# A change to a kernel

A Trainium2 kernel in raw Bass. Each change is traced through the code before it is run; then its result is given, and at the end why.

## The inputs

From the reference program:

~~~python
D_MODEL = 2048
BATCH = 1
SEQ = 256
DEPTH = 1
N_META = 16
CONV_W = D_MODEL // 2
N_CONV_GROUPS = 16
CONV_K = 3
RWKV_W = D_MODEL // 2
HEAD_N = 64
N_RWKV_HEADS = RWKV_W // HEAD_N
DECAY_LORA = 96
AAA_LORA = 96
GATE_LORA = 256
D_FF = 5632
FFN_K = 3
RMS_EPS = 1e-6
GN_EPS = 64e-5
DECAY_SCALE = math.exp(-0.5)
CONV_COLS = 3 * CONV_W
RWKV_COLS = 3 * RWKV_W + DECAY_LORA + AAA_LORA + GATE_LORA
IN_COLS = CONV_COLS + RWKV_COLS
N_MIXERS = 4
HEAD_DIM = 64
N_HEADS = D_MODEL // HEAD_DIM
N_KV_HEADS = N_HEADS // 4
GQA_GROUP = N_HEADS // N_KV_HEADS
WINDOW = 128
Q_BLOCK = 128
DIFF_HEADS = D_MODEL // (2 * HEAD_DIM)
DIFF_V_DIM = 2 * HEAD_DIM
HGRN_HEAD_DIM = 128
HGRN_HEADS = D_MODEL // HGRN_HEAD_DIM
HGRN_CHUNK = 64
IDX_HEADS = 16
IDX_DIM = 64
TOPK_MAX = 256
CONV_WIDTH = 3
NUM_BUCKETS = 32
MAX_DISTANCE = 128
N_SWA = len(range(0, DEPTH, N_MIXERS))
N_DIFF = len(range(1, DEPTH, N_MIXERS))
N_HGRN = len(range(2, DEPTH, N_MIXERS))
SWA_IN = sum(SWA_SPLITS)
def setup_inputs(seed=0):
    out = dict(first_inputs(seed))
    for name, value in second_inputs(seed + 1).items():
        if name != "x":
            out[name + "_2"] = value
    return out
def setup_inputs(seed=0):
    import zlib
    import numpy as np
    out = dict(_drawn_inputs(seed))
    spreads = {}
    factors = {'w_decay_up': 8.0, 'k_k': 7.489, 'ln_x_b': 3.223, 'swa_sinks_2': 5.346}
    for name, (base, spread) in spreads.items():
        noise = np.random.default_rng([zlib.crc32(name.encode()), seed]).standard_normal(out[name].shape)
        drawn = base * np.exp(spread * noise) if base else spread * noise
        out[name] = __import__('jax').numpy.asarray(drawn.astype(out[name].dtype))
    for name, factor in factors.items():
        out[name] = (out[name] * factor).astype(out[name].dtype)
    return out
~~~

## The kernel

This version passes the check below. Parts that the changes do not touch are left out, as marked.

~~~python
import math
from contextlib import ExitStack
import numpy as np
import concourse.bass as bass
from concourse import mybir
F32 = mybir.dt.float32
F32R = mybir.dt.float32r
ALU = mybir.AluOpType
ACT = mybir.ActivationFunctionType
P = 128
D = 2048
KT = D // P
SEQ = 256
# ... lines 14 to 17 left out
RW = D // 2
# ... lines 19 to 21 left out
N_HEADS = 32
QB = 128
# ... lines 24 to 31 left out
PROJECTIONS = [("w_in", 13, 8), ("w_out", 4, 8), ("gate_up", 22, 8), ("down", 4, 22),
               ("in2", 6, 8), ("out2", 4, 8), ("up2", 22, 8), ("down2", 4, 22)]
FIRST, GROUPS, CHUNKS = {}, {}, {}
_n = 0
for _name, _g, _c in PROJECTIONS:
    FIRST[_name], GROUPS[_name], CHUNKS[_name] = _n, _g, _c
    _n += _g * _c
N_CHUNKS = _n
RING = 4
# ... lines 41 to 66 left out
FIRST_FILL = 7 * 8
# ... lines 68 to 81 left out
WEAVE_FIRST = FIRST["in2"] + 24
# ... lines 83 to 103 left out
def program(nc, d):
    with ExitStack() as ctx:
# ... lines 106 to 119 left out
        wh = persistent("wh", [P, RING, 2, 512], F32R)
        wl = persistent("wl", [P, RING, 2, 512], F32R)
        vec = persistent("vec", [P, N_VEC])
        ident = persistent("ident", [P, P])
        ones = persistent("ones", [P, P])
        bones = persistent("bones", [P, P])
        rstd = persistent("rstd", [P, L])
        rstd_post = persistent("rstd_post", [P, L])
        LENT = base[0] - 4 * L
        sq = persistent("sq", [P, 2, L])
        sq_sum = persistent("sq_sum", [P, L])
        sq_last = persistent("sq_last", [P, 4, L])
        root = at("root", [P, L], F32, base[0] - 4 * L)
        eps = persistent("eps", [P, 1])
        gn_eps = persistent("gn_eps", [P, 8])
        squares = persistent("squares", [P, 2, 4])
# ... lines 136 to 141 stand in the diff
        h = region("h", [P, KT, L], 0)
        xx = region("xx", [P, 2, KT, L], 17408, F32R)
        xh, xl = xx[:, 0], xx[:, 1]
        x2 = region("x2", [P, KT, 2, SEQ], 17408, F32R)
        second = region("second", [P, 4, SEQ], 34816)
        z = region("z", [P, 28, L + 1], 52224)
        ych = region("ych", [P, RT, LG], 82816, F32R)
        ycl = region("ycl", [P, RT, LG], 91072, F32R)
        cum = region("cum", [P, RT, L], 99328)
        pe1 = region("pe1", [P, RT, C + 1], 108032)
        pinv = region("pinv", [P, RT, C], 110112)
# ... lines 153 to 203 left out
        acth, actl = act2[:, :, 0], act2[:, :, 1]
        mixf = region("mixf", [P, KT, SEQ], 52224)
        ht = region("ht", [P, 2, D], 17408)
        gain = region("gain", [P, D], 33792)
        ft = region("ft", [P, 2, D], 52224)
        spent = at("spent", [P, 512], F32, LENT)
# ... lines 210 to 213 left out
        bias = region("bias", [P, N_HEADS, SEQ], 80896)
# ... lines 215 to 228 left out
        ps = ctx.enter_context(nc.psum_tensor("ps", [P, 8, 512], F32))
        landed = [sem(f"landed{i}") for i in range(RING)]
        high_ready, low_ready, chunk_used = sem("high_ready"), sem("low_ready"), sem("chunk_used")
# ... lines 232 to 241 left out
        column_ready, row_done, row_again = sem("column_ready"), sem("row_done"), sem("row_again")
# ... lines 243 to 250 left out
        stored, second_ready = sem("stored"), sem("second_ready")
        ht_ready, gain_landed, half_done = sem("ht_ready"), sem("gain_landed"), sem("half_done")
        squared, partial_ready, spread_root, spread_ready = (sem("squared"), sem("partial_ready"), sem("spread_root"),
                                                             sem("spread_ready"))
        ft_ready, out_ready = sem("ft_ready"), sem("out_ready")
# ... lines 256 to 301 left out
            if name in OUTPUTS:
                return [(0, 0, 0, n)]
            first = min(n, 512 - n)
            return [(0, n, 0, first)] + ([(1, n, first, n - first)] if first < n else [])
        def x_halves(name):
            if name == "up2":
                return x2[:, :, 0], x2[:, :, 1]
            if name == "gate_up":
                return xh[:, :, TG:L], xl[:, :, TG:L]
            return xh, xl
        def token_parts(name):
# ... lines 313 to 322 stand in the diff
        Z_BANK = [7] * LAST + [5]
        SPREAD_BANK = [7] * LAST + [5]
        TA = T0[LAST - 1]
        TILE_HALF = [slice(0, 4), slice(4, 8)]
        def level(c, l):
            return sum(LEVELS[:c]) + l + 1
        def inner(c, l):
            return sum(LEVELS[:c]) - c + l
        def turned_level(c, l):
            return sum(LEVELS[:c]) - c + l + 1
        def not_last(c, l):
# ... lines 334 to 342 left out
        HEAD_ROWS = [slice(0, HEAD), slice(HEAD, P)]
        block = ctx.enter_context(nc.Block())
        @block.sync
        def _(sp):
            def tiles_in(j):
                sp.dma_start(h[:, 2 * j:2 * j + 2, :], d["ht"][:, 2 * j:2 * j + 2, :]).then_inc(h_landed[j], 16)
            constants = [(ones, "ones", consts), (table, "table", consts), (onehot, "onehot", consts),
                         (maskrow, "maskrow", consts), (ident, "ident", consts), (bones, "bones", consts),
# ... lines 351 to 353 left out
            for name, groups, chunks in PROJECTIONS:
                weights = d[name]
                first = FIRST[name]
                if first == 0:
                    for j in range(RING):
                        if j == 1:
                            sp.wait_ge(h_landed[0], 16)
                        if j >= 2:
                            sp.wait_ge(landed[j - 2], 16)
                        if j == 0:
                            sp.dma_start(raw[:, 0, 0], weights[0, :, 0]).then_inc(half_landed, 16)
                            sp.dma_start(raw[:, 0, 1], weights[0, :, 1]).then_inc(landed[0], 16)
                            continue
                        sp.dma_start(raw[:, j], weights[j]).then_inc(landed[j], 16)
                        tiles_in(j)
                    later = constants
                    for n in range(RING, 4 * RING):
                        sp.wait_ge(low_ready, n - RING + 1)
                        sp.dma_start(raw[:, n % RING], weights[n]).then_inc(landed[n % RING], 16)
                        if n < 2 * RING:
                            tiles_in(n)
                            continue
                        for dst, src, sem_of in later[0:2]:
                            sp.dma_start(dst[:], d[src]).then_inc(sem_of, 16)
                        later = later[2:]
                        if n == 3 * RING - 1:
                            sp.dma_start(vec[:, KT:N_VEC], d["vec"][:, KT:N_VEC]).then_inc(vec_rest, 16)
                start = 4 if first == 0 else 0
                with sp.Fori(start, groups * chunks // RING) as i:
                    for j in range(RING):
                        sp.wait_ge(low_ready, i * RING + (first + j - RING + 1))
                        sp.dma_start(raw[:, j], weights[i * RING + j]).then_inc(landed[j], 16)
# ... lines 386 to 392 stand in the diff
            pool.wait_ge(z_edge_zero, 1)
            pool.memset(gn_eps[:], GN_EPS).then_inc(eps_ready, 1)
            pool.wait_ge(eps_ready, 1)
            pool.memset(eps[:], RMS_EPS).then_inc(eps_ready, 1)
            pool.memset(sq_last[:, 0, 0:P], 1.0).then_inc(spare_ready, 1)
            pool.memset(z[:, 2:4, 1:TR + 1], 0.0).then_inc(z_edge_zero, 1)
            pool.memset(z[:, 12:20, 1:TR + 1], 0.0).then_inc(z_edge_zero, 1)
            pool.wait_ge(eps_ready, 2)
            for s, (name, n) in enumerate(SUMS):
                q0 = SQ0[name]
                def add(k, slot):
                    pool.wait_ge(sq_ready, q0 + k + 1)
                    pool.wait_ge(sq_added, q0 + k)
                    pool.tensor_tensor(sq_sum[:, 0:n], sq_sum[:, 0:n], sq[:, slot, 0:n], ALU.add).then_inc(sq_added, 1)
# ... lines 407 to 442 left out
        def _(act):
            def high(n, slot):
                if not isinstance(n, int):
                    act.wait_ge(landed[slot], (n - slot) * (16 // RING) + 16)
                    act.wait_ge(chunk_used, n - (RING - 1))
                else:
                    act.wait_ge(landed[slot], 16 * (n // RING + 1))
                    if n >= RING:
                        act.wait_ge(chunk_used, n - RING + 1)
                act.activation(wh[:, slot], raw[:, slot], ACT.Copy).then_inc(high_ready, 1)
            def highs(first, count, slot=0):
                if isinstance(first, int):
                    count = clamp(first, count)
                for c in range(count):
                    high(first + c, (slot + c) % RING)
            def clamp(first, count):
                return max(0, min(count, N_CHUNKS - first))
            def square(src, index, n):
                if index >= 2:
                    act.wait_ge(sq_added, index - 1)
                act.activation(sq[:, index % 2, 0:n], src, ACT.Square).then_inc(sq_ready, 1)
            def take_root(name):
                act.wait_ge(ss_done, SUM[name] + 1)
                if name in OUTPUTS:
                    n = TOKENS[name]
                    b, _, m = token_parts(name)[-1]
                    act.activation(root_column[0:m, 0:b + 1], ps[0:m, 0:b + 1, 0], ACT.Sqrt, scale=1.0 / D,
                                   bias=eps[0:m, 0:1]).then_inc(root_ready, 1)
                    highs(kept(name), 1, kept(name) % RING)
                    act.wait_ge(row_again, OUTPUTS.index(name) + 1)
                    act.activation(rstd_post[:, 0:n], ps[:, 2, 0:n], ACT.Copy).then_inc(rstd_ready, 1)
                    return
                for b, col, t, n in sum_parts(name):
                    last = act.activation(root[:, t:t + n], ps[:, b, col:col + n], ACT.Sqrt, scale=1.0 / D, bias=eps[:, 0:1])
                last.then_inc(root_ready, 1)
            def x_tile(name, k, t0, gain):
                n = TOKENS[name]
                act.activation(x_halves(name)[0][:, k, 0:n], h[:, k, t0:t0 + n], ACT.Copy, scale=vcol(gain, k)).then_inc(x_high, 1)
                if FIRST[name]:
                    square(h[:, k, t0:t0 + n], SQ0[name] + k, n)
            def opening(name, tile):
                first = FIRST[name]
                for c in range(8):
# ... lines 486 to 488 left out
                    if c == 0 and first == 0:
                        act.wait_ge(half_landed, 16)
                        act.activation(wh[:, 0, 0], raw[:, 0, 0], ACT.Copy).then_inc(half_high, 1)
                    if c == 1 and first == 0:
                        act.activation(wh[:, 1, 1], raw[:, 1, 1], ACT.Copy).then_inc(high_ready, 1)
# ... lines 494 to 500 left out
                    if c == 0:
                        act.wait_ge(landed[0], 16)
                        act.activation(wh[:, 0, 1], raw[:, 0, 1], ACT.Copy).then_inc(high_ready, 1)
                        act.wait_ge(landed[1], 16)
                        act.activation(wh[:, 1, 0], raw[:, 1, 0], ACT.Copy).then_inc(half_high, 1)
# ... lines 506 to 520 left out
            def mix_group(name, g, src, n):
                if g == 3:
                    x = OUTPUTS.index(name)
                    for k in range(4):
                        if k < 3:
                            act.wait_ge(tile_done, 3 * x + k + 1)
                        else:
                            act.wait_ge(chunk_used, FIRST[name] + 4 * CHUNKS[name])
                        if k < 2:
                            square(ps[:, 4 + k, 0:n], SQ0[name] + KT - 4 + k, n)
                        else:
                            act.activation(sq_last[:, k - 2, 0:n], ps[:, 4 + k, 0:n], ACT.Square).then_inc(last_sq, 1)
                    return
                if name in WIDE:
                    b = 4 * (g % 2)
                    act.wait_ge(chunk_used, FIRST[name] + (g + 1) * CHUNKS[name])
                    act.activation(second[:], ps[:, b:b + 4, SEQ:2 * SEQ], ACT.Copy).then_inc(second_ready, 1)
# ... lines 538 to 541 left out
                for k in range(4 * g, 4 * g + 4):
                    act.activation(src[:, k, :], src[:, k, :], ACT.Copy, scale=vcol(POST_GAIN[name], k)).then_inc(gained, 1)
            def kept(name):
                return min(FIRST[name] + 4 * CHUNKS[name] + RING - 1, N_CHUNKS)
            def plain(name, evacuate, skipped=0, stops={}, ahead=0, late=0):
                first, per = FIRST[name], CHUNKS[name]
                for g in range(skipped, GROUPS[name]):
                    start = first + g * per + RING
                    count = clamp(start, per)
# ... lines 551 to 554 left out
                    if name in OUTPUTS and g == GROUPS[name] - 1:
                        count = min(count, per - 1)
                        act.activation(warmed[:, 2 + OUTPUTS.index(name):3 + OUTPUTS.index(name)], eps[:], ACT.Sqrt)
# ... lines 558 to 569 left out
            def more(first, count):
                slot = first % RING
                with act.Fori(0, count // RING) as i:
                    highs(i * RING + first, RING, slot)
                highs(first + count // RING * RING, count % RING, slot)
            act.dma_start(h[:, 0:2, :], d["ht"][:, 0:2, :]).then_inc(h_landed[0], 16)
            act.dma_start(vec[:, 0:KT], d["vec"][:, 0:KT]).then_inc(vec_landed, 16)
            act.wait_ge(eps_ready, 2)
            act.activation(warmed[:, 1:2], eps[:], ACT.Sqrt)
# ... lines 579 to 600 left out
            def lengths(half):
                act.wait_ge(pre_pe, 5 + half)
                act.activation(rkr[:, TILE_HALF[half]], ps[:, 4:8, 0:L], ACT.Sqrt).then_inc(pre_act, 1)
# ... lines 604 to 613 left out
            act.activation(rkr[:], kn[:], ACT.Square).then_inc(pre_act, 1)
# ... lines 615 to 620 left out
            def decays(c):
# ... lines 622 to 625 left out
                act.activation(pe1[:, :, 1:n + 1], cum[:, :, t0:t0 + n], ACT.Exp, scale=-DECAY_SCALE).then_inc(exp_ready, 1)
                act.activation(pinv[:, :, 0:n], cum[:, :, t0:t0 + n], ACT.Exp, scale=DECAY_SCALE).then_inc(exp_ready, 1)
# ... lines 628 to 631 left out
            def conv_high(half):
                act.wait_ge(yv_ready, half + 1)
                act.activation(ych[:, TILE_HALF[half]], bg[:], ACT.Copy).then_inc(y_high, 1)
# ... lines 635 to 639 left out
            def squares_of_y(c):
                n, t0 = CHUNK_LENGTHS[c], T0[c]
                act.wait_ge(y_ready, c + 1)
                act.activation(ysq[c][:, :, 0:n], kn[:, :, t0:t0 + n], ACT.Square).then_inc(ysq_ready, 1)
            def spread_of_y(c):
                n = CHUNK_LENGTHS[c]
                act.wait_ge(spread_done, c + 1)
                act.activation(ysq[c][:, :, 0:n], bank(SPREAD_BANK[c])[:, :, 0:n], ACT.Sqrt, scale=1.0 / HEAD,
                               bias=gn_eps[:, 0:1]).then_inc(yroot_ready, 1)
            def gates(half):
                act.wait_ge(bk_ready, 2 * N_RC)
                for f in range(4 * half, 4 * half + 4):
                    act.wait_ge(gate_done, f + 1)
                    act.activation(gate[:, f], ps[:, f % 4, 0:LG], ACT.Copy)
                    act.activation(gatew[:, f], ps[:, f % 4, 0:LG], ACT.Copy, scale=vcol("ln_w", f)).then_inc(gate_read, 1)
                    if f == 5:
                        conv_high(1)
            for c in range(N_RC):
# ... lines 658 to 660 left out
                act.activation(vb[:], bank(4), ACT.Copy).then_inc(vb_ready, 1)
                if c < LAST:
                    act.wait_ge(b_turned, c + 1)
                    act.activation(bt[:], bank(5), ACT.Copy).then_inc(bt_ready, 1)
                refill(SLOT[c, "turn"])
                for l in range(1, LEVELS[c]):
                    act.wait_ge(q_done, inner(c, l))
                    act.activation(qb[:], bank(4), ACT.Copy).then_inc(q_ready, 1)
                    if l == 1 and c < LAST:
                        decays(c + 1)
                    if l == 2 and c < LAST:
                        act.wait_ge(k_turned, c + 1)
                        act.activation(kt[:], bank(5), ACT.Copy).then_inc(kt_ready, 1)
# ... lines 674 to 681 left out
                    if l == LEVELS[c] - 1:
                        act.wait_ge(z_done, c + 1)
                        act.activation(zb[:], bank(Z_BANK[c]), ACT.Copy).then_inc(zb_ready, 1)
                    refill(SLOT[c, f"J{l}"])
                act.wait_ge(u_done, c + 1)
                act.activation(ub[:], bank(5), ACT.Copy).then_inc(u_ready, 1)
                refill(SLOT[c, "update"])
                act.wait_ge(y_done, c + 1)
                if c == LAST:
                    act.activation(by_half(ysq[c][:, :, 0:n]), halves(6)[:, :, :, 0:n], ACT.Square).then_inc(ysq_ready, 1)
                act.activation(by_half(kn[:, :, t0:t0 + n]), halves(6)[:, :, :, 0:n], ACT.Copy).then_inc(y_ready, 1)
# ... lines 693 to 697 left out
            act.activation(yrh[:, :, 0:TA - TG], yg[:, :, 0:TA - TG], ACT.Copy).then_inc(y_high, 1)
# ... lines 699 to 701 left out
            act.activation(yrh[:, :, TA - TG:LG], yg[:, :, TA - TG:LG], ACT.Copy).then_inc(y_high, 1)
            act.dma_start(h[:], d["ht"]).then_inc(h_again, 16)
            plain("w_out", lambda g: mix_group("w_out", g, mix, LG), ahead=4, late=4)
            take_root("w_out")
            def residual_tile(name, k, t0, gain, base):
                act.wait_ge(h_ready, base + k + 1)
                x_tile(name, k, t0, gain)
            def feed_forward(name, block2):
                first = FIRST[name]
# ... lines 711 to 716 left out
                def activated(p):
                    act.wait_ge(av_ready, p + P0 + 1)
                    act.activation(acth[:, bass.ds(p * 4, 4), :], av[:], ACT.Copy).then_inc(act_high, 1)
                def low_halves(p, half):
                    act.wait_ge(chunk_used, p * 16 + (first + 8 + 8 * half))
                    act.wait_ge(group_read, p * 2 + (G0[name] + half - 1))
                    act.wait_ge(rstd_ready, SUM[name] + 1)
                    act.activation(ups[half][:], ps[:, 4 * half:4 * half + 4, SEQ:2 * SEQ], ACT.Copy).then_inc(ups_ready, 1)
# ... lines 725 to 757 left out
            act.dma_start(bias[:], bias_src).then_inc(bias_landed, 16)
            highs(FIRST["in2"] + 19, 3, 3)
            act.wait_ge(chunk_used, FIRST["in2"] + 16)
            act.wait_ge(group_read, G0["in2"] + 1)
            act.wait_ge(rows_ready, 1)
            act.activation(vt[:, 0], ps[:, 4, :], ACT.Copy, scale=rstd_rows[:, 0:1])
            act.activation(vt[:, 1], ps[:, 5, :], ACT.Copy, scale=rstd_rows[:, 1:2]).then_inc(group_read, 1)
            highs(FIRST["in2"] + 22, 3, 2)
            highs(FIRST["in2"] + 25, 3, 1)
            def softmax_pair(i):
# ... lines 768 to 773 left out
                for e in range(2):
                    for b, cols in enumerate((slice(0, QB + 1), slice(QB + 1, SINKW))):
                        last = act.activation(pr[:, s, e, cols], sc[:, s, e, cols], ACT.Exp, scale=-1.0,
                                              bias=negmax[:, s, e, b:b + 1], accum_out=rowsum[:, s, e, b:b + 1])
# ... lines 778 to 780 left out
            def turn_out(i):
# ... lines 782 to 784 left out
                act.activation(pt[:, i % 2].rearrange("p t q -> p (t q)"),
                               ps[:, 6:8, :].rearrange("p b n -> p (b n)")[:, 0:6 * QB], ACT.Copy).then_inc(pt_ready, 1)
            def out_high(i):
                act.wait_ge(o_done, i + 1)
                act.activation(y2h[:, i], ps[:, 7, SEQ:2 * SEQ], ACT.Copy).then_inc(o_high, 1)
# ... lines 790 to 807 left out
            act.wait_ge(chunk_used, FIRST["down2"])
            act.dma_start(gain[:], bass.AP(d["gain"].tensor, 0, [[0, P], [1, D]])).then_inc(gain_landed, 16)
            def square_rows(g, t):
                if g + t:
                    act.wait_ge(squared, 2 * g + t)
                act.activation(spent[:], ps[:, 2 * g + t, :], ACT.Square, accum_out=squares[:, t, g:g + 1]).then_inc(squared, 1)
            def squares_of_rows(g):
                if g < 3:
                    act.wait_ge(chunk_used, FIRST["down2"] + (g + 1) * CHUNKS["down2"])
                    square_rows(g, 0)
                    square_rows(g, 1)
                    if g == 2:
# ... lines 820 to 834 stand in the diff
            steps = Count()
            def half_split(n, kk):
                dve.wait_ge((half_high, high_ready)[kk], n + 1)
                dve.tensor_tensor(wl[:, n, kk], raw[:, n, kk], wh[:, n, kk].bitcast(F32), ALU.subtract).then_inc((half_low, low_ready)[kk], 1)
            def low(n, slot):
                dve.wait_ge(high_ready, n + 1)
                dve.tensor_tensor(wl[:, slot], raw[:, slot], wh[:, slot].bitcast(F32), ALU.subtract).then_inc(low_ready, 1)
            def lows(first, count, slot=0):
                for c in range(count):
                    low(first + c, (slot + c) % RING)
            def clamp(first, count):
                return max(0, min(count, N_CHUNKS - first))
            def more(first, count):
                slot = first % RING
                with dve.Fori(0, count // RING) as i:
                    lows(i * RING + first, RING, slot)
                lows(first + count // RING * RING, count % RING, slot)
# ... lines 852 to 856 left out
            def inverse_column_of(name):
                dve.wait_ge(root_ready, SUM[name] + 1)
                b, _, m = token_parts(name)[-1]
                dve.reciprocal(inverse_column[0:m, 0:b + 1], root_column[0:m, 0:b + 1]).then_inc(column_ready, 1)
                dve.wait_ge(row_done, OUTPUTS.index(name) + 1)
            def x_low_tile(name, k, t0, gain):
# ... lines 863 to 865 left out
                dve.scalar_tensor_tensor(low[:, k, 0:n], h[:, k, t0:t0 + n], vcol(gain, k), high[:, k, 0:n].bitcast(F32),
                                         ALU.mult, ALU.subtract).then_inc(x_low, 1)
            def opening(name, pair):
                first = FIRST[name]
# ... lines 870 to 888 left out
                inverse_root(name, rstd)
            def plain(name, evacuate, skipped=0, stops={}, middles={}, ahead=0, late=0):
                first, per = FIRST[name], CHUNKS[name]
                for g in range(skipped, GROUPS[name]):
                    start = first + g * per + RING
                    count = clamp(start, per)
# ... lines 895 to 898 left out
                    if name in OUTPUTS and g == GROUPS[name] - 1:
                        count = min(count, per - 1)
# ... lines 901 to 916 left out
            def group_full(name, g):
                ahead = {("w_out", 0): 4, ("in2", 0): 6}.get((name, g), 0)
                dve.wait_ge(chunk_used, FIRST[name] + (g + 1) * CHUNKS[name] + ahead)
# ... lines 920 to 932 left out
            def z_read(g):
                group_full("w_in", g)
                b = 4 * (g % 2)
                if g == 0:
                    dve.wait_ge(z_edge_zero, 3)
                    dve.tensor_tensor(z[:, 0:2, 1:L + 1], ps[:, 0:2, 0:L], over(rstd[:, 0:L], 2), ALU.mult)
                    dve.tensor_tensor(z[:, 2:4, TR + 1:L + 1], ps[:, 2:4, TR:L], over(rstd[:, TR:L], 2),
                                      ALU.mult).then_inc(group_read, 1)
                    return
                if g in (3, 4):
                    dve.tensor_tensor(z[:, 4 * g:4 * g + 4, TR + 1:L + 1], ps[:, b:b + 4, 0:L - TR], over(rstd[:, TR:L], 4),
                                      ALU.mult).then_inc(group_read, 1)
                    return
                if g == 6:
                    dve.tensor_tensor(z[:, 24:26, 1:L + 1], ps[:, 0:2, 0:L], over(rstd[:, 0:L], 2), ALU.mult).then_inc(front_read, 1)
                    dve.tensor_tensor(z[:, 26:28, 1:L + 1], ps[:, 2:4, 0:L], over(rstd[:, 0:L], 2), ALU.mult).then_inc(group_read, 1)
                    return
                dve.tensor_tensor(z[:, 4 * g:4 * g + 4, 1:L + 1], ps[:, b:b + 4, 0:L], over(rstd[:, 0:L], 4),
# ... lines 951 to 1058 left out
            def conv_read(s):
# ... lines 1060 to 1063 left out
                dve.wait_ge(chunk_used, 8 * (g + 1))
                if part == 2:
# ... lines 1066 to 1068 left out
                    dve.tensor_tensor(bg[:, 0:2], ps[:, 0:2, 2:LG + 2], over(rstd[:, TG:L], 2), ALU.mult).then_inc(front_read, 1)
                    dve.tensor_tensor(bg[:, 2:4], ps[:, 2:4, 2:LG + 2], over(rstd[:, TG:L], 2), ALU.mult).then_inc(group_read, 1)
                else:
# ... lines 1072 to 1074 left out
                    dve.tensor_tensor(dst[:, 0:2], ps[:, 0:2, 0:LG + 2], over(rstd[:, TG - 2:L], 2), ALU.mult).then_inc(front_read, 1)
                    dve.tensor_tensor(dst[:, 2:4], ps[:, 2:4, 0:LG + 2], over(rstd[:, TG - 2:L], 2), ALU.mult).then_inc(group_read, 1)
# ... lines 1077 to 1303 left out
            def residual_pairs(name, src, n, t0, gain):
                base = 16 * (XSPLIT[name] - 1)
                def pair(c):
# ... lines 1307 to 1311 left out
                    for k in (2 * c, 2 * c + 1):
                        dve.wait_ge(h_ready, base + k + 1)
                        x_low_tile(name, k, t0, gain)
                    if c < 7:
                        residual(src, n, t0, 2 * c + 2, 2)
                    if c == 0:
                        lows(FIRST[name] + 3, 1, 3)
                    if c == 1:
                        lows(FIRST[name] + 4, 1)
# ... lines 1321 to 1340 left out
            def feed_forward(name, block2):
                first = FIRST[name]
                P0 = PAIRS if block2 else 0
                n = TOKENS[name]
                def joined(p, half, dst):
# ... lines 1346 to 1348 left out
                    dve.tensor_tensor(dst, dst, over(rstd[:, n - SEQ:n], 4), ALU.mult).then_inc(dve_step, 1)
                    dve.wait_ge(dve_step, steps.add())
                def gated(p):
# ... lines 1352 to 1357 left out
                    dve.wait_ge(chunk_used, p * 16 + (first + (14 if opened else 8)))
# ... lines 1359 to 1363 left out
                    else:
                        dve.tensor_tensor(gt[:, :, off:off + n], ps[:, 0:4, 0:n], over(rstd[:, 0:n], 4), ALU.mult).then_inc(group_read, 1)
# ... lines 1366 to 1368 left out
                def upped(p):
                    def between(x):
                        lows(p * 16 + (first + 21 + x), 1, 1 + x)
                    dve.wait_ge(chunk_used, p * 16 + (first + 16))
                    if block2:
                        if isinstance(p, int) and p == 0:
                            dve.tensor_tensor(gt[:, :, 2:2 + SEQ], ps[:, 4:8, 0:SEQ], over(rstd[:, 0:SEQ], 4),
# ... lines 1376 to 1381 left out
                    else:
                        if isinstance(p, int) and p == 0:
                            dve.tensor_tensor(ut[:], ps[:, 4:8, 0:SEQ], over(rstd[:, 2:2 + SEQ], 4), ALU.mult).then_inc(group_read, 1)
# ... lines 1385 to 1391 left out
                def split(p):
                    dve.wait_ge(av_ready, p + P0 + 1)
                    dve.wait_ge(act_high, p + P0 + 1)
                    dve.tensor_tensor(actl[:, bass.ds(p * 4, 4), :], av[:], acth[:, bass.ds(p * 4, 4), :].bitcast(F32),
# ... lines 1396 to 1421 left out
            def evacuate_in2(g):
                group_full("in2", g)
                r = over(rstd[:, 0:SEQ], 4)
                if g >= 2:
                    f = 4 * g - 8
                    dve.scalar_tensor_tensor(qf[:, f:f + 1, :], ps[:, 0:1, 0:SEQ], HEAD ** -0.5, over(rstd[:, 0:SEQ], 1),
                                             ALU.mult, ALU.mult).then_inc(q_first, 1)
                    ins = dve.scalar_tensor_tensor(qf[:, f + 1:f + 4, :], ps[:, 1:4, 0:SEQ], HEAD ** -0.5,
                                                   over(rstd[:, 0:SEQ], 3), ALU.mult, ALU.mult)
# ... lines 1431 to 1434 left out
            lows(FIRST["in2"] + 17, 4, 1)
            dve.wait_ge(rows_turned, 1)
            dve.tensor_copy(rstd_rows[:], ps[:, 6, 0:2]).then_inc(rows_ready, 1)
            lows(FIRST["in2"] + 21, 4, 1)
            def head(i, e):
                return 4 * (2 * (i // 4) + e) + i % 4
            def scores(i):
# ... lines 1442 to 1445 left out
                for e in range(2):
                    rev = bias[:, head(i, e), ::-1]
# ... lines 1448 to 1453 left out
            def normalise(i):
# ... lines 1455 to 1460 left out
                for e in range(2):
                    for b, cols in enumerate((slice(0, QB), slice(QB + 1, SINKW - 1))):
# ... lines 1463 to 1467 left out
            for i in range(N_PAIRS + 2):
# ... lines 1469 to 1472 left out
                if i < N_PAIRS:
# ... lines 1474 to 1479 left out
                    if i == 0:
                        lows(FIRST["in2"] + 25, 3, 1)
# ... lines 1482 to 1496 left out
            def gain_rows(g, t):
                part = slice(512 * g, 512 * g + 512)
                dve.wait_ge(squared, 2 * g + t + 1)
                dve.tensor_tensor(ft[:, t, part], ps[:, 2 * g + t, :], gain[:, part], ALU.mult).then_inc(ft_ready, 1)
            def gained_rows(g):
                if g < 3:
                    group_full("down2", g)
                    if g == 0:
                        dve.wait_ge(gain_landed, 16)
                    gain_rows(g, 0)
                    gain_rows(g, 1)
                    if g == 2:
                        dve.wait_ge(squared, 6)
                        dve.tensor_reduce(partial[:], squares[:, :, 0:3], mybir.AxisListType.X, ALU.add).then_inc(dve_step, 1)
                        dve.wait_ge(dve_step, steps.add())
                        dve.tensor_scalar(partial[:], partial[:], 1.0 / D, RMS_EPS, ALU.mult, ALU.add).then_inc(partial_ready, 1)
# ... lines 1513 to 1522 stand in the diff
                            dve.scalar_tensor_tensor(ft[:, t, f0:f1], ft[:, t, f0:f1], spread[:, t:t + 1], ht[:, t, f0:f1],
                                                     ALU.mult, ALU.add).then_inc(out_ready, 1)
            def block_of_h(x):
                q, tb = x % 4, x // 4
                t, tokens = tb // 4, slice(32 * (tb % 4), 32 * (tb % 4 + 1))
                rows = ht[tokens, t].rearrange("p (k f) -> p k f", f=P)
                dve.transpose(rows[:, :, 32 * q:32 * q + 32],
                              h[32 * q:32 * q + 32, :, TU + 32 * tb:TU + 32 * (tb + 1)]).then_inc(ht_ready, 1)
            def rows_of_h(g):
                first, per = FIRST["down2"], CHUNKS["down2"]
                start = first + g * per + RING
# ... lines 1534 to 1537 left out
                for x in range(1, per):
# ... lines 1539 to 1541 left out
            first, per = FIRST["down2"], CHUNKS["down2"]
            more(first + RING + 8, per - 8)
            rows_of_h(1)
            rows_of_h(2)
            lows(first + 3 * per + RING, 1, (first + 3 * per) % RING)
            gained_rows(2)
            more(first + 3 * per + RING + 1, per - RING - 1)
            gained_rows(3)
        @block.tensor
        def _(pe):
            def group(name, g, parity, moving, n, before=None):
                per = CHUNKS[name]
                chunks_of(name, g * per + FIRST[name], (FIRST[name] + parity * per) % RING, parity, moving, n,
                          range(per), before)
            def last_group(name, moving, n):
                per = CHUNKS[name]
                n0 = FIRST[name] + 3 * per
                pe.wait_ge(group_read, G0[name] + 2)
                for c in range(per):
                    pe.wait_ge(low_ready, n0 + c + 1)
                    slot = (n0 + c) % RING
                    order = [(kk, m) for kk in range(2) for m in range(4)]
                    if c == per - 1:
                        order = [(kk, m) for m in range(4) for kk in range(2)]
                    for kk, m in order:
                        k = 2 * c + kk
                        hi, lo = moving(k)
                        out = ps[:, 4 + m, 0:n]
                        w_high, w_low = wh[:, slot, kk, m * P:(m + 1) * P], wl[:, slot, kk, m * P:(m + 1) * P]
                        pe.matmul(out, w_high, hi, start=(k == 0), stop=False)
                        pe.matmul(out, w_high, lo, start=False, stop=False)
                        last = pe.matmul(out, w_low, hi, start=False, stop=(k == 2 * per - 1))
                        if c == per - 1 and kk and m < 3:
                            last.then_inc(tile_done, 1)
                    last.then_inc(chunk_used, 1)
            def chunks_of(name, n0, slot0, parity, moving, n, rows, before=None, whole=True, skip=(0, 0, 0, 0)):
                per = CHUNKS[name]
                for c in rows:
                    if whole:
                        pe.wait_ge(low_ready, n0 + (c - rows[0] + 1))
                    slot = (slot0 + c - rows[0]) % RING
                    for kk in range(2):
                        k = 2 * c + kk
                        hi, lo = moving(k)
                        if before and lo is not None and FIRST[name] and k == 0:
                            pe.wait_ge(x_high, 16 * XSPLIT[name] + 1)
                            for w in (wh, wl):
                                for m in range(4):
                                    if m == 3:
                                        pe.wait_ge(h_ready, 16 * (XSPLIT[name] - 1) + 2)
                                    pe.matmul(ps[:, 4 * parity + m, 0:n], w[:, slot, 0, m * P:(m + 1) * P], hi, start=(w is wh),
                                              stop=False)
                            before(0)
                            for m in range(4):
                                last = pe.matmul(ps[:, 4 * parity + m, 0:n], wh[:, slot, 0, m * P:(m + 1) * P], lo, start=False,
# ... lines 1597 to 1600 left out
                        for m in range(4):
                            out = ps[:, 4 * parity + m, skip[m]:n]
                            w_high, w_low = wh[:, slot, kk, m * P:(m + 1) * P], wl[:, slot, kk, m * P:(m + 1) * P]
                            if lo is None:
                                pe.matmul(ps[:, 4 * parity + m, :].rearrange("p (s n) -> p s n", s=2), w_high, hi,
                                          start=(k == 0), stop=False)
                                last = pe.matmul(out, w_low, hi[:, 0], start=False, stop=(k == 2 * per - 1))
# ... lines 1608 to 1611 left out
                            last = pe.matmul(out, w_low, high, start=False, stop=(k == 2 * per - 1))
                    last.then_inc(chunk_used, 1)
# ... lines 1614 to 1616 left out
            def square_sum(name):
# ... lines 1618 to 1634 left out
                if output:
                    spare(3, 3)
                    pe.wait_ge(column_ready, OUTPUTS.index(name) + 1)
                    for row_bank, done in ((3, row_done), (2, row_again)):
                        for b, t, m in token_parts(name):
                            last = pe.matmul(ps[:, row_bank, t:t + m], inverse_column[0:m, b:b + 1].broadcast_to([m, P]),
                                             ident[0:m, 0:m], start=True, stop=True)
# ... lines 1642 to 1651 left out
            def open_two(name, moving, n, second=None):
                for x, (g, c) in enumerate(TWO):
                    at_chunk = FIRST[name] + x
# ... lines 1655 to 1743 left out
            def fill(s):
                for x in FILL[s]:
                    n, kk = FIRST_FILL + x // 2, x % 2
# ... lines 1747 to 1767 left out
                    if kk:
                        last.then_inc(chunk_used, 1)
# ... lines 1770 to 2007 left out
            chunks_of("w_out", FIRST["w_out"] + 4, 0, 1, y_of, LG, range(0, 4))
            pe.wait_ge(y_low, 4)
            chunks_of("w_out", FIRST["w_out"] + 8, 0, 0, y_of, LG, range(4, 8))
            chunks_of("w_out", FIRST["w_out"] + 12, 0, 1, y_of, LG, range(4, 8))
# ... lines 2012 to 2039 left out
            def values_by_rows(n, c):
                pe.wait_ge(low_ready, n + 1)
                for kk in range(2):
                    k = 2 * c + kk
                    for t in range(2):
                        tokens, out = slice(QB * t, QB * (t + 1)), ps[:, 4 + t, :]
                        pe.matmul(out, xh[:, k, tokens], wh[:, n % RING, kk, :], start=(k == 0), stop=False)
                        pe.matmul(out, xh[:, k, tokens], wl[:, n % RING, kk, :], start=False, stop=False)
                        last = pe.matmul(out, xl[:, k, tokens], wh[:, n % RING, kk, :], start=False, stop=(k == KT - 1))
                last.then_inc(chunk_used, 1)
                if c == 6:
                    pe.wait_ge(rstd_ready, SUM["in2"] + 1)
                    for t in range(2):
                        last = pe.matmul(ps[:, 6, t:t + 1], rstd[:, QB * t:QB * (t + 1)], ident[:, 0:1], start=True, stop=True)
                    last.then_inc(rows_turned, 1)
            open_two("in2", (x_of(SEQ), x_of(SEQ)), (SEQ, SEQ), values_by_rows)
            def in2_piece(g, c0, c1):
                n0 = FIRST["in2"] + 8 * g + c0
# ... lines 2058 to 2061 left out
            def fill_attention(part):
                for x in part:
                    n, kk = WEAVE_FIRST + x // 2, x % 2
                    if kk == 0:
# ... lines 2066 to 2076 left out
                    for m in range(4):
                        w_high, w_low = wh[:, n % RING, kk, m * P:(m + 1) * P], wl[:, n % RING, kk, m * P:(m + 1) * P]
# ... lines 2079 to 2085 left out
                    if kk:
                        last.then_inc(chunk_used, 1)
            def scores(i):
# ... lines 2089 to 2095 left out
                for b, (q0, cols) in enumerate(((0, slice(0, QB)), (QB, slice(QB, 384)))):
# ... lines 2097 to 2100 left out
            def turn(i):
# ... lines 2102 to 2105 left out
                for e in range(2):
                    for t, col in enumerate((0, QB + 1, 2 * QB + 1)):
                        x = 3 * e + t
                        last = pe.transpose(ps[:, 6 + x // 4, QB * (x % 4):QB * (x % 4 + 1)], pr[:, i % 2, e, col:col + QB], ident[:])
# ... lines 2110 to 2132 left out
            n0 = FIRST["out2"] + WOVEN_OUT
            chunks_of("out2", n0, n0 % RING, 0, lambda k: (yy[:, k], None), SEQ, range(WOVEN_OUT, 8),
                      lambda k: pe.wait_ge(o_low, k + 1))
            pe.wait_ge(o_low, N_PAIRS)
            group("out2", 1, 1, lambda k: (yy[:, k], None), SEQ)
            pe.wait_ge(group_read, G0["out2"] + 1)
            group("out2", 2, 0, lambda k: (yy[:, k], None), SEQ)
            last_group("out2", lambda k: (yy[:, k, 0], yy[:, k, 1]), SEQ)
            square_sum("out2")
            feed_forward("up2")
            per = CHUNKS["down2"]
            for g in range(4):
                if g < 2:
# ... lines 2146 to 2153 stand in the diff
                    k = 2 * c + kk
                    if t == 0:
                        pe.wait_ge(low_ready, n + 1)
                    if g == 0 and t == 0:
                        pe.wait_ge(act_low, PAIRS + k // 4 + 1)
                    tokens = slice(P * t, P * (t + 1))
                    out = ps[:, 2 * g + t, :]
                    pe.matmul(out, acth[:, k, tokens], wh[:, slot, kk, :], start=(k == 0), stop=False)
                    pe.matmul(out, acth[:, k, tokens], wl[:, slot, kk, :], start=False, stop=False)
                    last = pe.matmul(out, actl[:, k, tokens], wh[:, slot, kk, :], start=False, stop=(k == 2 * per - 1))
                    if kk and t:
# ... lines 2165 to 2170 stand in the diff
    rows, cols = w.shape
    w = w.reshape(rows // 256, 2, P, cols // 512, 512)
    return np.ascontiguousarray(w.transpose(3, 0, 2, 1, 4)).reshape(-1, P, 2, 512)
def _pad(w, axis, n):
    widths = [(0, 0)] * w.ndim
    widths[axis] = (0, n)
    return np.pad(w, widths)
def _lora_parts(v, axis):
    a, b, c = np.split(v, [LORA, 2 * LORA], axis=axis)
    return [_pad(a, axis, P - LORA), _pad(b, axis, P - LORA), c]
def _constants():
# ... lines 2182 to 2200 left out
    return {"ident": np.eye(P), "ones": np.ones((P, P)), "bones": same_head, "lmask": lmask, "gmask": gmask,
            "identc": identc, "center": center, "reset": reset, "onehot": onehot, "maskrow": maskrow}
_OUT = (P, 2, D)
def kernel(**inputs):
# ... lines 2205 to 2210 left out
    order = np.r_[RW:2 * RW, 0:RW, 2 * RW:3 * RW]
    columns = _lora_parts(rwkv[:, 3 * RW:], 1) + [rwkv[:, order]]
    for half in range(2):
        cut = slice(512 * half, 512 * half + 512)
        columns += [gate_c[:, cut], hx[:, cut], gate_b[:, cut]]
    gate, up = np.split(a["w_gate_up"], 2, axis=1)
    gate_up = np.stack([gate.reshape(D, -1, 512), up.reshape(D, -1, 512)], axis=2).reshape(D, -1)
    up2 = a["ffn_w_up_2"][0].reshape(D, 2, -1, 512).transpose(0, 2, 1, 3).reshape(D, -1)
    heads = a["swa_w_in_2"][0][:, :D].reshape(D, 4, 2, 4, HEAD).transpose(0, 1, 3, 2, 4).reshape(D, D)
    in2 = np.concatenate([a["swa_w_in_2"][0][:, D:], heads], axis=1)
    out2 = a["swa_w_out_2"][0].reshape(4, 2, 4, HEAD, D).transpose(0, 2, 1, 3, 4).reshape(D, D)
    mu = np.concatenate(_lora_parts(a["mu_rwkv"][3 * RW:], 0) + [a["mu_rwkv"][order]])
# ... lines 2223 to 2229 left out
    arrays = {
        "ht": hidden.T.reshape(KT, P, L).transpose(1, 0, 2),
        "w_in": _chunks(np.concatenate(columns, axis=1)), "w_out": w_out, "gate_up": opened(_chunks(gate_up)),
        "down": _chunks(a["w_down"]), "in2": opened(_chunks(in2)), "out2": _chunks(out2), "up2": opened(_chunks(up2)),
        "down2": _chunks(a["ffn_w_down_2"][0]),
        "vec": np.concatenate([_features(v) for v in vectors], axis=1),
        "wdu": a["w_decay_up"], "aup": a["a_up"], "gup": a["g_up"].reshape(2, P, RW).transpose(1, 0, 2),
        "gain": a["norm_g_2"][0][3:4], "table": a["rel_bias_table_2"], "sinks": np.broadcast_to(a["swa_sinks_2"][0], (P, N_HEADS)),
# ... lines 2238 to 2248 left out
    return np.ascontiguousarray(out.transpose(1, 0, 2).reshape(SEQ, D))[None]
~~~

## The check

Each version is built for the chip and then run in the instruction-level simulator with its race detector on. The run must end, and the outputs must be finite and agree with the reference within bounds. A version can fail by a data race, a semaphore race, a deadlock, NaN or inf, wrong values, a read of memory that it has not written, or a refusal by the build. The simulator fills memory that was never written with NaN and refuses most reads of bytes that still belong to an earlier tile.

## Change 1, to the kernel above

~~~diff
--- before.py
+++ after.py
@@ -136,6 +136,7 @@
         sums = persistent("sums", [P, 2, 2])
         partial, spread = sums[:, 0], sums[:, 1]
         warmed = gn_eps
+        last_squares, last_partial = gn_eps[:, 6:7], gn_eps[:, 7:8]
         R = base[0]
         def region(name, shape, offset, dt=F32):
             return at(name, shape, dt, R + offset)
@@ -313,10 +314,11 @@
             parts = -(-TOKENS[name] // P)
             m = TOKENS[name] // parts
             return [(b, m * b, m) for b in range(parts)]
+        diagonal = rstd[:, 0:P]
         root_column, inverse_column = root[:, 0:3], root[:, 4:7]
         XSPLIT = {"w_in": 0, "gate_up": 1, "in2": 2, "up2": 3}
         PAIRS = D_FF // 512
-        OUT_PARTS = [(0, 0, 1024), (0, 1024, D), (1, 0, 1024), (1, 1024, 1536), (1, 1536, D)]
+        OUT_PARTS = [(0, 0, 1024), (0, 1024, D), (1, 512, 1152), (1, 1152, 1664), (1, 1664, D)]
         N_RC = len(CHUNK_LENGTHS)
         T0 = [sum(CHUNK_LENGTHS[:c]) for c in range(N_RC)]
         LAST = N_RC - 1
@@ -386,7 +388,7 @@
             for x, (t, f0, f1) in enumerate(OUT_PARTS):
                 sp.wait_ge(out_ready, x + 1)
                 sp.dma_start(d["out"][:, t, f0:f1], ft[:, t, f0:f1]).then_inc(stored, 16)
-            sp.wait_ge(stored, 16 * len(OUT_PARTS))
+            sp.wait_ge(stored, 16 * (len(OUT_PARTS) + 1))
         @block.gpsimd
         def _(pool):
             pool.memset(z[:, :, 0:1], 0.0).then_inc(z_edge_zero, 1)
@@ -820,15 +822,22 @@
                         act.activation(warmed[:, 5:6], eps[:], ACT.Sqrt)
                     return
                 act.wait_ge(partial_ready, 1)
-                for t in range(2):
-                    if t == 0:
-                        act.wait_ge(half_done, 1)
-                    else:
-                        act.wait_ge(chunk_used, N_CHUNKS)
-                    square_rows(g, t)
-                    act.wait_ge(squared, 7 + t)
-                    act.activation(spread[:, t:t + 1], squares[:, t, 3:4], ACT.Sqrt, scale=1.0 / D,
-                                   bias=partial[:, t:t + 1]).then_inc(spread_root, 1)
+                act.wait_ge(half_done, 1)
+                square_rows(3, 0)
+                act.wait_ge(squared, 7)
+                act.activation(spread[:, 0:1], squares[:, 0, 3:4], ACT.Sqrt, scale=1.0 / D,
+                               bias=partial[:, 0:1]).then_inc(spread_root, 1)
+                act.wait_ge(half_done, 2)
+                act.activation(spent[:, 0:SEQ], ps[:, 7, 0:SEQ], ACT.Square, accum_out=squares[:, 1, 3:4]).then_inc(squared, 1)
+                act.wait_ge(chunk_used, N_CHUNKS)
+                act.activation(spent[:, SEQ:512], ps[:, 7, SEQ:512], ACT.Square, accum_out=last_squares).then_inc(squared, 1)
+                act.wait_ge(squared, 9)
+                act.wait_ge(partial_ready, 2)
+                act.activation(spread[:, 1:2], last_squares, ACT.Sqrt, scale=1.0 / D, bias=last_partial).then_inc(spread_root, 1)
+                act.wait_ge(row_done, 4)
+                act.activation(ft[:, 1, 0:512], ps[:, 0, :], ACT.Copy).then_inc(ft_ready, 1)
+                act.wait_ge(ft_ready, 10)
+                act.dma_start(d["out"][:, 1, 0:512], ft[:, 1, 0:512]).then_inc(stored, 16)
             plain("down2", squares_of_rows, ahead=8)
         @block.vector
         def _(dve):
@@ -1513,10 +1522,20 @@
                     return
                 dve.wait_ge(ht_ready, 32)
                 for t in range(2):
-                    gain_rows(g, t)
+                    if t == 0:
+                        gain_rows(3, 0)
+                    else:
+                        dve.wait_ge(squared, 8)
+                        dve.scalar_tensor_tensor(last_partial, squares[:, 1, 3:4], 1.0 / D, partial[:, 1:2], ALU.mult,
+                                                 ALU.add).then_inc(partial_ready, 1)
+                        dve.tensor_tensor(ft[:, 1, 1536:1792], ps[:, 7, 0:SEQ], gain[:, 1536:1792], ALU.mult)
+                        dve.wait_ge(chunk_used, N_CHUNKS)
+                        dve.tensor_tensor(ft[:, 1, 1792:D], ps[:, 7, SEQ:512], gain[:, 1792:D], ALU.mult).then_inc(ft_ready, 1)
                     dve.wait_ge(spread_root, t + 1)
                     dve.reciprocal(spread[:, t:t + 1], spread[:, t:t + 1]).then_inc(spread_ready, 1)
                     dve.wait_ge(spread_ready, t + 1)
+                    if t:
+                        dve.tensor_scalar(diagonal, ident[:], spread[:, 1:2], None, ALU.mult).then_inc(column_ready, 1)
                     dve.wait_ge(ft_ready, 7 + t)
                     for row, f0, f1 in OUT_PARTS:
                         if row == t:
@@ -2146,8 +2165,7 @@
                     pe.wait_ge(group_read, G0["down2"] - 1)
                 order = [(c, kk, t) for c in range(per) for kk in range(2) for t in range(2)]
                 if g == 3:
-                    tail = [(c, kk, t) for t in range(2) for c in range(per - 4, per) for kk in range(2)]
-                    order = order[:-16] + tail
+                    order = order[:-16] + [(c, kk, 0) for c in range(per - 4, per) for kk in range(2)]
                 for c, kk, t in order:
                     n = FIRST["down2"] + g * per + c
                     slot = n % RING
@@ -2165,6 +2183,26 @@
                         last.then_inc(chunk_used, 1)
                     elif (g, c, kk) == (3, per - 1, 1):
                         last.then_inc(half_done, 1)
+            tokens = slice(P, 2 * P)
+            for x in range(2):
+                columns = slice(SEQ * x, SEQ * (x + 1))
+                out = ps[:, 7, columns]
+                for c in range(per - 4, per):
+                    slot = (FIRST["down2"] + 3 * per + c) % RING
+                    for kk in range(2):
+                        k = 2 * c + kk
+                        pe.matmul(out, acth[:, k, tokens], wh[:, slot, kk, columns], start=False, stop=False)
+                        pe.matmul(out, acth[:, k, tokens], wl[:, slot, kk, columns], start=False, stop=False)
+                        last = pe.matmul(out, actl[:, k, tokens], wh[:, slot, kk, columns], start=False, stop=(x == 1 and k == 2 * per - 1))
+                    if x:
+                        last.then_inc(chunk_used, 1)
+                if x == 0:
+                    last.then_inc(half_done, 1)
+            pe.wait_ge(ft_ready, 6)
+            pe.wait_ge(ht_ready, 32)
+            pe.matmul(ps[:, 0, :], ident[:], ht[:, 1, 0:512], start=True, stop=False)
+            pe.wait_ge(column_ready, 4)
+            pe.matmul(ps[:, 0, :], diagonal, ft[:, 1, 0:512], start=False, stop=True).then_inc(row_done, 1)
 def _features(v):
     return np.asarray(v).reshape(-1, P).T
 def _chunks(w):
~~~

### Trace

1. Hunks in order.
 - `last_squares`, `last_partial` name `gn_eps[:, 6:7]` and `gn_eps[:, 7:8]`.
 - `diagonal = rstd[:, 0:P]`. Row 1 of `OUT_PARTS` becomes 512:1152, 1152:1664, 1664:2048.
 - SP's final wait on `stored` rises from 80 to 96.
 - ACT's tail splits bank 7 into two halves, uses `half_done` 2, `squared` 8 and 9, `partial_ready` 2, `row_done` 4, an `ft_ready` increment, an `ft_ready` wait of 10 and an output DMA.
 - DVE's tail forms `last_partial`, gains bank 7 in halves, and writes `diagonal` with a `column_ready` increment.
 - PE's order drops the t = 1 tail, replays it in two column halves of bank 7, then writes bank 0 with two matmuls.

2. Cells of `gn_eps` (8 columns). `warmed` is the same tensor. Printed writes through `warmed` use column 1, `2 + OUTPUTS.index(name)` and column 5. With three outputs the indexed writes are 2, 3 and 4, which fits 5 being separate and `row_done` 4 being the fourth value. Columns 6 and 7 are free, and both are written before being read: `accum_out=last_squares` before `squared` 9, and `last_partial` before `partial_ready` 2. ACT waits for both. This closes.

3. `diagonal` over `rstd`. The last printed users of `rstd` are the up2 evacuations, such as `over(rstd[:, n - SEQ:n], 4)`, on DVE itself. PE's use of it in `values_by_rows` is far earlier. DVE writes it after `dve.wait_ge(spread_ready, t + 1)`, and PE waits `column_ready` 4 before loading it. Three earlier increments come from `inverse_column_of`, so the fourth is this one. The tensor is [128, 128] fp32 and the moving operand is [128, 512] fp32, one bank of output. This closes.

4. PE loop, g = 3. `CHUNKS["down2"]` is 22, so the order has 88 entries. The last 16 cover c = 18..21 and are replaced by 8 entries with t = 0. Each t = 0 entry waits `low_ready`, so all four last chunks are ready before the replay. Their four slots are distinct, since RING is 4. No t = 1 entry runs for them in this loop, so their `chunk_used` increments come only in pass x = 1: four, reaching `N_CHUNKS`. `half_done` is 1 after c = 21, kk = 1, and 2 after pass x = 0. Bank 7 got its `start` at k = 0 over all 512 columns, so `start=False` accumulates as intended. The arithmetic closes.

5. Is bank 7 read while it is written? Pass x = 0 ends with `last.then_inc(half_done, 1)` and PE goes straight to x = 1, writing `ps[:, 7, 256:512]` with no wait. ACT, after `act.wait_ge(half_done, 2)`, reads `ps[:, 7, 0:SEQ]`. DVE reads the same half after `squared` 8. The bytes are disjoint, but bank and quadrants are the same. The Trainium skill's PSUM page says disjoint columns of one bank × quadrant still collide on the chip. Reads collide too: ACT and DVE both read columns 256:512 once `chunk_used` reaches `N_CHUNKS`. A byte-level detector would pass these accesses; a bank-level one would report them. This is a real hazard, and whether it is reported depends on that granularity.

6. `squared`. Groups 0 to 2 give 6, `square_rows(3, 0)` gives 7 (after waiting `2 * g + t` = 6), then 8 and 9, all from ACT in order. DVE's waits at 7 (inside `gain_rows(3, 0)`) and 8 match. `partial_ready` goes 1 and then 2, both from DVE. DVE's wait on `squared` 8 does not depend on anything later in ACT. `spread_root` reaches 2 after `partial_ready` 2. No cycle up to here.

7. Bank 0. PE waits `ft_ready` 6, meaning groups 0 to 2 are gained on DVE; each gain followed its square on ACT, so bank 0 is free of readers. `ht_ready` 32 covers `ht`. The second matmul reads `ft[:, 1, 0:512]`, written by `gain_rows(0, 1)`. ACT overwrites it only after `row_done` 4, which this matmul increments on completion. DVE's row-1 parts start at 512, so nothing else touches 0:512. The value, residual plus `ft` times the inverse root, is the one needed. This closes.

8. Does ACT's `act.wait_ge(ft_ready, 10)` ever pass? Count the increments.
 - `gain_rows` increments once per call. `gained_rows(0)`, `(1)` and `(2)` make two calls each: 6.
 - g = 3, t = 0: `gain_rows(3, 0)` makes 7.
 - g = 3, t = 1: the tensor_tensor into 1536:1792 carries no `then_inc`; the one into `ft[:, 1, 1792:D]` carries `.then_inc(ft_ready, 1)`: 8.
 - ACT's copy of `ps[:, 0, :]`: 9.

 `diagonal` and the `OUT_PARTS` loop increment `column_ready` and `out_ready`. The total is 9 and the wait asks for 10.

9. Could an unprinted line supply one more? The kept wait `dve.wait_ge(ft_ready, 7 + t)` guards the reads of the just-gained quarter, with 7 and 8 exactly the DVE count. An extra earlier increment would let that wait pass before its gain had completed. `ft` also shares region offset 52224 with `z` and `mixf`, so it is not in use before the final group. The calls of `gained_rows(0)` and `(1)` are in lines left out, but PE's `ft_ready` 6 and DVE's 7 agree with one call of each. The count stays at 9.

10. Consequence. ACT stands at the wait, so `act.dma_start(d["out"][:, 1, 0:512], ...)` is never issued. SP's five parts give `stored` 80, and its final wait of `16 * (len(OUT_PARTS) + 1)` = 96 never passes. No other engine adds to `ft_ready`. This holds on every schedule.

11. Remaining: output coverage. Row 0 is 0:1024 and 1024:2048; row 1 is ACT's 0:512 and then 512:2048 in three parts. That is complete. Both DMA issuers add to `stored`, but only the full total is waited for, so that semaphore would be sound.

12. Ranking. The `ft_ready` wait of 10 against 9 increments is certain on every schedule and leaves ACT and SP waiting for ever. The shared bank 7 of step 5 comes earlier in time, but its report hangs on the checker working by bank rather than by bytes. The forecast is a hang, with a bank conflict as the alternative.

Verdict before the run: it deadlocks (chance of passing: 4 in 100).

### Result

The version failed with a data race.

~~~text
PsumBankConflict: PSUM bank conflict (core 0): Activation READ(ps) and the earlier PE WRITE(ps) both use PSUM bank 7, partitions 0-31, and nothing orders them: the earlier instruction is PE instruction #16748 and engine Activation is only synchronized with PE instructions through #16745.
Prior Instruction I-18604 :  PE Matmult out=[dt.float32@ps_set+3840:[[4096, 128], [1, 256]]] in=[dt.float32r@wh_set+256:[[4096, 128], [1, 256]], dt.float32r@act2_set+18816:[[22528, 128], [1, 128]]] start_tensor_calc=False stop_tensor_calc=False tile_size=(128, 128) tile_position=(0, 0) 
Current Instruction I-3096 : ACT Activation wait:S[half_done]>=2 out=[dt.float32@spent_set:[[512, 128], [1, 256]], dt.float32@squares_set+7:[[8, 128], [1, 1]]] in=[dt.float32@ps_set+3584:[[4096, 128], [1, 256]], 0, 1, 0] func=ActivationFunctionType.Square  update:S[squared]++1
~~~

## Trying a fix

Step 5 found it: the message's Activation read of `ps` bank 7 waits `half_done` 2, synchronized through #16745, while PE #16748 writes columns 256:512 there. The second half needs another bank, bank 1, and DVE's reads must follow `squared` 9. Step 8's hidden wait of 10 becomes 9.

~~~diff
--- before.py
+++ after.py
@@ -831,5 +831,5 @@
                 act.activation(spent[:, 0:SEQ], ps[:, 7, 0:SEQ], ACT.Square, accum_out=squares[:, 1, 3:4]).then_inc(squared, 1)
                 act.wait_ge(chunk_used, N_CHUNKS)
-                act.activation(spent[:, SEQ:512], ps[:, 7, SEQ:512], ACT.Square, accum_out=last_squares).then_inc(squared, 1)
+                act.activation(spent[:, SEQ:512], ps[:, 1, SEQ:512], ACT.Square, accum_out=last_squares).then_inc(squared, 1)
                 act.wait_ge(squared, 9)
                 act.wait_ge(partial_ready, 2)
@@ -837,5 +837,5 @@
                 act.wait_ge(row_done, 4)
                 act.activation(ft[:, 1, 0:512], ps[:, 0, :], ACT.Copy).then_inc(ft_ready, 1)
-                act.wait_ge(ft_ready, 10)
+                act.wait_ge(ft_ready, 9)
                 act.dma_start(d["out"][:, 1, 0:512], ft[:, 1, 0:512]).then_inc(stored, 16)
             plain("down2", squares_of_rows, ahead=8)
@@ -1530,6 +1530,6 @@
                                                  ALU.add).then_inc(partial_ready, 1)
                         dve.tensor_tensor(ft[:, 1, 1536:1792], ps[:, 7, 0:SEQ], gain[:, 1536:1792], ALU.mult)
-                        dve.wait_ge(chunk_used, N_CHUNKS)
-                        dve.tensor_tensor(ft[:, 1, 1792:D], ps[:, 7, SEQ:512], gain[:, 1792:D], ALU.mult).then_inc(ft_ready, 1)
+                        dve.wait_ge(squared, 9)
+                        dve.tensor_tensor(ft[:, 1, 1792:D], ps[:, 1, SEQ:512], gain[:, 1792:D], ALU.mult).then_inc(ft_ready, 1)
                     dve.wait_ge(spread_root, t + 1)
                     dve.reciprocal(spread[:, t:t + 1], spread[:, t:t + 1]).then_inc(spread_ready, 1)
@@ -2167,4 +2167,6 @@
                 if g == 3:
                     order = order[:-16] + [(c, kk, 0) for c in range(per - 4, per) for kk in range(2)]
+                    tail_halves = ((7, slice(0, SEQ)), (1, slice(SEQ, 512)))
+                    pe.wait_ge(ft_ready, 2)
                 for c, kk, t in order:
                     n = FIRST["down2"] + g * per + c
@@ -2176,8 +2178,9 @@
                         pe.wait_ge(act_low, PAIRS + k // 4 + 1)
                     tokens = slice(P * t, P * (t + 1))
-                    out = ps[:, 2 * g + t, :]
-                    pe.matmul(out, acth[:, k, tokens], wh[:, slot, kk, :], start=(k == 0), stop=False)
-                    pe.matmul(out, acth[:, k, tokens], wl[:, slot, kk, :], start=False, stop=False)
-                    last = pe.matmul(out, actl[:, k, tokens], wh[:, slot, kk, :], start=False, stop=(k == 2 * per - 1))
+                    for half_bank, columns in (tail_halves if g == 3 and t else ((2 * g + t, slice(0, 512)),)):
+                        out = ps[:, half_bank, columns]
+                        pe.matmul(out, acth[:, k, tokens], wh[:, slot, kk, columns], start=(k == 0), stop=False)
+                        pe.matmul(out, acth[:, k, tokens], wl[:, slot, kk, columns], start=False, stop=False)
+                        last = pe.matmul(out, actl[:, k, tokens], wh[:, slot, kk, columns], start=False, stop=(k == 2 * per - 1))
                     if kk and t:
                         last.then_inc(chunk_used, 1)
@@ -2185,7 +2188,6 @@
                         last.then_inc(half_done, 1)
             tokens = slice(P, 2 * P)
-            for x in range(2):
-                columns = slice(SEQ * x, SEQ * (x + 1))
-                out = ps[:, 7, columns]
+            for x, (half_bank, columns) in enumerate(tail_halves):
+                out = ps[:, half_bank, columns]
                 for c in range(per - 4, per):
                     slot = (FIRST["down2"] + 3 * per + c) % RING
@@ -2194,5 +2196,5 @@
                         pe.matmul(out, acth[:, k, tokens], wh[:, slot, kk, columns], start=False, stop=False)
                         pe.matmul(out, acth[:, k, tokens], wl[:, slot, kk, columns], start=False, stop=False)
-                        last = pe.matmul(out, actl[:, k, tokens], wh[:, slot, kk, columns], start=False, stop=(x == 1 and k == 2 * per - 1))
+                        last = pe.matmul(out, actl[:, k, tokens], wh[:, slot, kk, columns], start=False, stop=(k == 2 * per - 1))
                     if x:
                         last.then_inc(chunk_used, 1)
~~~

Each half now accumulates in its own bank from `k == 0`, so early reads of bank 7 meet no PE write. `ft_ready` 2 releases bank 1 after its group 0 readers, and `squared` 9 orders the last two readers. Nine increments satisfy ACT's wait. The new PE wait likely cannot close a cycle, since group 0 should be gained before group 3 begins. Left-out lines and the fp32 bank 0 sum remain the risks; passing is favoured. Chance of passing: 83 in 100.

The patched version passed the check.

The pass confirms that separate banks remove the conflict and that nine `ft_ready` increments suffice; the patched version was not run on a chip. The patch cures the fault and keeps the early square. A second bank is needed only to keep that overlap. DVE's last gain now follows ACT's last square; only that read waits for `squared` 9, and its read of bank 7 still waits for `squared` 8. That `ft_ready` 2 closes no cycle was said from left-out lines; the pass bears it out. `squared` 9 was not tested alone.

## Why change 1 failed

The deciding rule is the Trainium skill's PSUM page: two engines must not use one bank × quadrant at the same time, even at disjoint columns. The page measures error 1004 and wrong data there, so overlap on a chip would do harm. Before the change, ACT waited `chunk_used` at `N_CHUNKS` ahead of `square_rows(3, 1)`, and `gain_rows` held DVE back until that square was done.

The trace in hindsight. Step 5 found the exact pair of accesses and quoted the right rule, then left it open with "whether it is reported depends on that granularity". Step 12 ranked the hang above it for being certain. The order was printed: no wait stands between `last.then_inc(half_done, 1)` and the 24 matmuls of x = 1, while the hang needs ACT to reach its last wait, well after that read.

Step 5 also named DVE's read of `ps[:, 7, 0:SEQ]` after `squared` 8, likewise unordered with PE, and the two readers of columns 256:512. The patched version separates the first by bank and orders the second by `squared` 9. Step 6's semaphore counts hold.

The count in step 8 holds on recount: 6 + 1 + 1 + 1 = 9 against a wait of 10. That hang was not run, since the conflict came first; the patched version keeps the nine increments and waits for 9. Step 9's remark that `ft` is not in use before the final group is wrong if it means the last group of `down2`, since `gain_rows` writes `ft` from group 0 on; the count does not rest on it.

To carry over. Wherever two engines use one PSUM bank, as when its accumulation is split by columns so that another engine can start on the finished part, check the order by bank × quadrant, not by bytes, reads against reads included. Rank a conflict there ahead of any hang that lies later on the same engine.
